# A change to a kernel

A Trainium2 kernel in raw Bass. Each change is traced through the code before it is run; then its result is given, and at the end why.

## The inputs

From the reference program:

~~~python
D_MODEL = 1024
BATCH = 1
SEQ = 256
DEPTH = 1
CHUNK = 64
Q_BLOCK = 128
EPS = 1e-6
FOX_HEADS = 4
FOX_DIM = 128
GDN_HEADS = 4
GDN_DK = 128
GDN_DV = 128
GDN_CONV = 4
SB_HEADS = 4
SB_DIM = 128
MEM_TOKENS = 256
MEM_HEADS = 4
MEM_DIM = 128
D_FF = 2816
FFN_CONV = 3
N_BRANCH = 3
FOX_W = FOX_HEADS * FOX_DIM
GDN_KW = GDN_HEADS * GDN_DK
GDN_VW = GDN_HEADS * GDN_DV
SB_W = SB_HEADS * SB_DIM
MEM_W = MEM_HEADS * MEM_DIM
IN_SPLITS = (
    FOX_W, FOX_W, FOX_W, FOX_HEADS,
    GDN_KW, GDN_KW, GDN_VW, GDN_HEADS, GDN_HEADS, GDN_VW,
    SB_W, SB_W, SB_W,
    N_BRANCH * D_MODEL,
)
N_IN = sum(IN_SPLITS)
RET_WIDTH = D_MODEL // 2
RET_HEADS = 4
RET_HEAD_DIM = RET_WIDTH // RET_HEADS
CONV_WIDTH = D_MODEL - RET_WIDTH
CONV_GROUPS = 8
CONV_K = 3
MIX_WIDTH = RET_WIDTH + CONV_WIDTH
IN_COLS = 4 * RET_WIDTH + 3 * CONV_WIDTH
CHUNK_2 = 128
ROPE_BASE = 10000.0
N_GROUPS = 8
EXPERTS_PER_GROUP = 8
N_EXPERTS = N_GROUPS * EXPERTS_PER_GROUP
TOP_K = 2
MOE_BLOCK = 128
def setup_inputs(seed=0):
    out = dict(first_inputs(seed))
    for name, value in second_inputs(seed + 1).items():
        if name != "x":
            out[name + "_2"] = value
    return out
def setup_inputs(seed=0):
    import zlib
    import numpy as np
    out = dict(_drawn_inputs(seed))
    spreads = {}
    factors = {'fox_qnorm': 5.192,
     'fox_knorm': 7.632,
     'gdn_onorm': 3.56,
     'gate_bias': 8.0,
     'norm_xq': 8.0,
     'norm_mem': 8.0,
     'mq_norm': 8.0,
     'mk_norm': 8.0,
     'ffn_conv_b': 4.565,
     'ret_gn_w_2': 5.577,
     'norm2_w_2': 3.207,
     'router_g_b_2': 8.0,
     'router_e_b_2': 8.0,
     'final_norm_w_2': 2.845}
    for name, (base, spread) in spreads.items():
        noise = np.random.default_rng([zlib.crc32(name.encode()), seed]).standard_normal(out[name].shape)
        drawn = base * np.exp(spread * noise) if base else spread * noise
        out[name] = __import__('jax').numpy.asarray(drawn.astype(out[name].dtype))
    for name, factor in factors.items():
        out[name] = (out[name] * factor).astype(out[name].dtype)
    return out
~~~

## The kernel

This version passes the check below. Parts that the changes do not touch are left out, as marked.

~~~python
from contextlib import ExitStack
import numpy as np
import concourse.bass as bass
from concourse import mybir
ALU = mybir.AluOpType
ACT = mybir.ActivationFunctionType
F32 = mybir.dt.float32
I32 = mybir.dt.int32
BF16 = mybir.dt.bfloat16
F32R = mybir.dt.float32r
AX = mybir.AxisListType.X
P = 128
T = 256
TT = T // P
D = 1024
DC = D // P
# ... lines 17 to 20 left out
E = 64
CAP = 32
GROUP = 4
NG = E // GROUP
MAXPASS = T // CAP
EPS = 1e-6
SCALE = P ** -0.5
NEG = -1e30
ROWS_W = 64 + H
SLOT = 4096
UNIT = 2048
RAW = 5
HIGH = 3
def columns(*parts):
    at, n = {}, 0
    for name, width in parts:
        at[name] = slice(n, n + width)
# ... lines 38 to 44 stand in the diff
C2, NC2 = columns(("rot", P), ("cosq", T), ("sinq", T), ("cosk", T), ("sink", T), ("decay", H * 384))
SM, NSM = columns(("norm_mix", DC), ("norm_xq", DC), ("norm_mem", DC), ("norm_ffn", DC), ("norm1", DC),
                  ("norm2", DC), ("final", DC), ("fox_q", 1), ("fox_k", 1), ("gdn_o", 1), ("mq", 1), ("mk", 1),
                  ("ret_gn", H), ("gate_b", 3 * DC), ("gdn_conv", 48), ("ffn_conv", 6 * FC), ("ffn_b", 2 * FC),
                  ("conv2", 12), ("rows", 3))
UNITS = [f"{_w}{_u}" for _w in ("gq", "gk", "gv", "gz", "fq", "fk", "fv", "sq", "sk", "sv") for _u in range(2)]
for _b in "acb":
    UNITS += [f"g{_b}00", f"g{_b}01", f"o{_b}_0", f"g{_b}10", f"g{_b}11", f"o{_b}_1"]
# ... lines 53 to 58 left out
def program(nc, c1_in, c2_in, sm_in, rb_in, x_in, mem_in, dense_in, rows_w_in, router_w_in, final_w_in, experts_in, out):
    with ExitStack() as ctx:
        sems = {}
        def sem(name):
            if name not in sems:
                sems[name] = ctx.enter_context(nc.semaphore(name))
            return sems[name]
# ... lines 66 to 68 left out
        psum = ctx.enter_context(nc.psum_tensor("psum", [P, 8, 512], F32))
        warm_out = ctx.enter_context(nc.sbuf_tensor("warm_out", [P, 16], F32))
        n_iter_i = ctx.enter_context(nc.sbuf_tensor("n_iter_i", [P, 1], I32))
        def half(v, w=T):
            return v.rearrange("p (a b) -> p a b", b=w)
        def placed(name, at, shape, dtype=F32):
# ... lines 75 to 77 left out
        def rounded(name, at, *shape):
            return placed(name, at, shape, F32R)
        def carve(stage, at, *parts):
            tensors = {}
            for name, *shape in parts:
                tensors[name] = placed(f"{stage}_{name}", at, shape)
# ... lines 84 to 93 left out
        B, LATE = carve("all", RINGS_END, ("c1", NC1), ("sm", NSM), ("rb", 72), ("x", DC, T), ("h", DC, T), ("h_lo", DC, T),
                        ("sq", DC, T))
        c1, sm, rb, x, h, sq = (B[k] for k in ("c1", "sm", "rb", "x", "h", "sq"))
# ... lines 97 to 133 left out
        X, X_END = carve("x", LATE, ("lg", TT, 72), ("one_g", TT, 8), ("el", TT, E), ("r", TT, 64),
                     ("gate", TT, E), ("member", TT, E), ("rank", TT, E), ("htok", TT, D), ("s", TT, GROUP * CAP),
                     ("sg", TT, GROUP * P), ("xt", DC, P), ("sil", P), ("act", P), ("actT", P), ("yb", T),
                     ("scat", T), ("count", 80))
        X["zero"] = placed("x_zero", X_END, (P,), BF16)
# ... lines 139 to 144 left out
        def C(name, rows=P, lo=0, n=None, base=0):
            s = C1[name]
            n = s.stop - s.start if n is None else n
            return c1[base:base + rows, s.start + lo:s.start + lo + n]
# ... lines 149 to 151 left out
        ident = C("ident")
        class Banks:
            def __init__(self, name, banks):
                self.banks, self.name, self.units = banks, name, {}
            def fill(self, pe, unit):
                n = len(self.units)
                self.units[unit] = n
                b, use = n % len(self.banks), n // len(self.banks)
                if use:
                    pe.wait_ge(sem(f"{self.name}_empty{b}"), use)
                return psum[:, self.banks[b], :]
            def filled(self, ins, unit):
                ins.then_inc(sem(f"{self.name}_full{self.units[unit] % len(self.banks)}"), 1)
            def skip(self, pe, unit):
                self.fill(pe, unit)
                b = self.units[unit] % len(self.banks)
                pe.sem_inc(sem(f"{self.name}_full{b}"), 1)
                pe.sem_inc(sem(f"{self.name}_empty{b}"), 1)
            def full(self, unit):
                n = self.units[unit]
                return sem(f"{self.name}_full{n % len(self.banks)}"), n // len(self.banks) + 1
            def wait(self, eng, unit):
                n = self.units[unit]
                eng.wait_ge(*self.full(unit))
                return psum[:, self.banks[n % len(self.banks)], :]
            def release(self, eng, unit):
                eng.sem_inc(sem(f"{self.name}_empty{self.units[unit] % len(self.banks)}"), 1)
            def emptied(self, ins, unit):
                ins.then_inc(sem(f"{self.name}_empty{self.units[unit] % len(self.banks)}"), 1)
        proj = Banks("proj", (0, 1, 2, 3))
        aux = Banks("aux", (4, 5, 6, 7))
        GU_BANK = (6, 4)
# ... lines 184 to 191 left out
        expert_dn = [E_W[f"dn{j}"] for j in range(GROUP)]
# ... lines 193 to 199 left out
        LATER = 2
# ... lines 201 to 223 left out
        def _(pe):
# ... lines 225 to 368 left out
            def pv(name, hd, ready, pt, v):
                ps = aux.fill(pe, f"{name}{hd}")
                pe.wait_ge(sem(ready), hd + 1)
                mm(ps[:, 0:T], v[:, 0, hd * P:(hd + 1) * P], pt[:, hd % 2, 0:T], start=True, stop=False,
                   skip_group_check=True)
                aux.filled(mm(ps[:, P:T], v[:, 1, hd * P:(hd + 1) * P], pt[:, hd % 2, T:384], start=False, stop=True,
                              skip_group_check=True), f"{name}{hd}")
# ... lines 376 to 383 left out
            def sb_sums(hd):
# ... lines 385 to 390 left out
                mm(ps[:, T:384], C("tri"), lk[:, T:384], start=False, stop=True,
                   skip_group_check=True).then_inc(sem("sb_sum"), 1)
# ... lines 393 to 482 left out
            def gate(b, hf, p):
# ... lines 484 to 486 left out
            def branch(b, src, ready, steps):
                steps = iter(steps)
# ... lines 489 to 577 left out
            def down(j):
                w = parts(f"D{j}", 2)
                ends = j == FC // 2 - 1
                steps = [(c, n) for c in range(2) for n in range(DC)]
# ... lines 582 to 645 left out
            def token_squares(*ks):
                for k in ks:
                    pe.wait_ge(sem("squares"), quarter("n2", k // 2) + (k == DC - 1))
                    for t in range(TT):
                        last = mm(ms_ps[:, t:t + 1], sq[:, k, t * P:(t + 1) * P], C("inv1024", n=1), start=(k == 0 and t == 0),
                                  stop=(k == DC - 1), skip_group_check=True)
                if k == DC - 1:
                    aux.filled(last, "ms_n2")
            def turn_h(*ks):
                for t in range(TT):
                    for k in ks:
                        hf, i = k // 4, k % 4
                        if i == 0:
                            htok_ps[t] = proj.fill(pe, f"htok{t}{hf}")
                        last = nc.tensor.transpose(htok_ps[t][:, i * P:(i + 1) * P], h[:, k, t * P:(t + 1) * P], ident)
                        if i == 3:
                            proj.filled(last, f"htok{t}{hf}")
# ... lines 663 to 679 left out
            token_squares(6)
            token_squares(7)
            router(7)
            turn_h(0, 1, 2, 3)
            turn_h(4, 5, 6, 7)
            def keep_x(*banks):
                for b in banks:
                    for t in range(TT):
# ... lines 688 to 697 stand in the diff
            ps = aux.fill(pe, "rank")
            mm(ps[:, 0:E], C("before"), X["member"][:, 0, :], start=True, stop=True)
            mm(ps[:, E:2 * E], C("ones", n=P), X["member"][:, 0, :], start=True, stop=False)
            aux.filled(mm(ps[:, E:2 * E], C("before"), X["member"][:, 1, :], start=False, stop=True), "rank")
            ps = aux.fill(pe, "count")
            mm(ps[:, 0:E], C("ones", n=P), X["member"][:, 0, :], start=True, stop=False)
            aux.filled(mm(ps[:, 0:E], C("ones", n=P), X["member"][:, 1, :], start=False, stop=True), "count")
            pe.wait_ge(sem("zeroed"), 1)
            def add_zeros(n):
# ... lines 707 to 718 stand in the diff
                    for s in range(4):
                        last = mm(half(psum[32 * s:32 * s + 32, GU_BANK[j % 2], 0:256], P),
                                  X["xt"][:, k, CAP * j:CAP * (j + 1)],
                                  expert_gu(j, k)[:, :, s * P:(s + 1) * P], start=(k == 0), stop=(k == DC - 1))
                    if first and j == 0 and k in (1, 3, 5):
                        last.then_inc(sem("gate_up"), 1)
# ... lines 725 to 738 stand in the diff
                    q = i * GROUP + (j + 1)
                    if j >= 2:
                        gate_up(i, j)
                    if j == 0:
                        pe.wait_ge(sem("places"), i + 1)
                    for t in range(TT):
                        last = nc.tensor.transpose(psum[:, 7, 256 + t * P:256 + (t + 1) * P],
                                                   X["sg"][:, t, j * P:(j + 1) * P], ident)
                    last.then_inc(sem("scatter"), 1)
                    pe.wait_ge(sem("e_act"), q)
                    nc.tensor.transpose(psum[:, GU_BANK[j % 2], 256:384], X["act"], ident).then_inc(sem("e_turned"), 1)
                    if j == 3:
                        add_zeros(16)
                    pe.wait_ge(sem("e_actT"), q)
                    pe.wait_ge(sem("scatter_kept"), q)
                    pe.wait_ge(sem(f"dn_loaded{j}"), (i + {0: 1, 1: 2, 2: 2, 3: 1}[j]) * 16)
                    for c in range(4):
                        if j == 3 and c == 2:
                            pe.wait_ge(sem("dn_loaded3_hi"), (i + 1) * 16)
                        for s in range(4):
                            last = mm(psum[32 * s:32 * s + 32, 7, 0:256], X["actT"][:, CAP * c:CAP * (c + 1)],
                                      expert_dn[j][:, c, s * T:(s + 1) * T], start=(c == 0), stop=(c == 3))
                    last.then_inc(sem("down"), 1)
                    pe.wait_ge(sem("e_y"), q)
                    for t in range(TT):
                        for s in range(4):
                            last = mm(psum[:, s, t * T:(t + 1) * T], X["scat"][32 * s:32 * s + 32, t * P:(t + 1) * P],
                                      X["yb"][32 * s:32 * s + 32, :], start=False, stop=False, skip_group_check=True)
            group_pass(0, True)
            pe.wait_ge(sem("n_iter"), 1)
            n_iter = pe.value_load(n_iter_i[0:1, 0:1], min_val=NG, max_val=NG * MAXPASS)
            with pe.Fori(1, n_iter) as i:
                group_pass(i)
            for b in range(4):
                last = mm(psum[:, b, 0:2], X["zero"][:, 0:P], X["zero"][:, 0:2], start=False, stop=True,
                          skip_group_check=True)
            last.then_inc(sem("moe_done"), 1)
        @block.scalar
        def _(act):
            chain = [0]
            ac = nc.scalar.activation
            def link(ins):
                chain[0] += 1
                ins.then_inc(sem("act_chain"), 1)
                act.wait_ge(sem("act_chain"), chain[0])
# ... lines 784 to 788 left out
            def root(unit, out, n=T, scale=1.0):
# ... lines 790 to 793 left out
                act.sem_inc(sem("root_ready"), 1)
            def squares(name, src, ready):
                for q in range(DC // 2):
                    act.wait_ge(*ready(q))
                    ac(sq[:, 2 * q:2 * q + 2, :], src[:, 2 * q:2 * q + 2, :], ACT.Square).then_inc(sem("squares"), 1)
            def high_parts(name, src, dst):
                for q in range(DC // 2):
                    act.wait_ge(sem("normed"), chunks(name, 2 * q + 1))
                    ac(dst[:, 2 * q:2 * q + 2, :], src[:, 2 * q:2 * q + 2, :], ACT.Copy).then_inc(sem("input_high"), 1)
            def gained_high(name, src, ready, gain, dst):
                for k in range(DC):
                    if k % 2 == 0:
                        act.wait_ge(*ready(k // 2))
                    ac(dst[:, k, :], src[:, k, :], ACT.Copy, scale=S_(gain, k)).then_inc(sem("gained_high"), 1)
            w_next = [0]
            def ahead(name, n=HIGH):
                while w_next[0] <= min(ORDER[name] + n, LAST):
# ... lines 811 to 814 left out
                    ac(high(w), raw[:, place(w), :], ACT.Copy).then_inc(sem("w_high"), 1)
# ... lines 816 to 821 left out
            def first_high(hf):
                c = slice(hf * UNIT // 2, (hf + 1) * UNIT // 2)
                act.wait_ge(sem("first_half_loaded") if hf == 0 else loaded(UNITS[0])[0], 16)
                ac(high(UNITS[0])[:, c], raw[:, place(UNITS[0]), c], ACT.Copy).then_inc(sem("w_high"), 1)
            for hf in range(2):
                act.wait_ge(sem(f"x_loaded{hf}"), 16)
                for k in range(hf * DC // 2, (hf + 1) * DC // 2):
                    ac(m_gained[0][:, k, :], x[:, k, :], ACT.Copy, scale=S_("norm_mix", k)).then_inc(sem("gained_high"), 1)
# ... lines 830 to 861 left out
            ac(rw[64:64 + H, 5, :], rw[64:64 + H, 4, :], ACT.Ln, bias=1.0).then_inc(sem("rows_ln"), 1)
# ... lines 863 to 882 left out
            ac(rw[64:64 + H, 1, :], rw[64:64 + H, 1, :], ACT.Exp).then_inc(sem("gdn_rows"), 1)
# ... lines 884 to 889 left out
            ac(A["tok"][:, :, 12:16], A["tok"][:, :, 0:4], ACT.Exp).then_inc(sem("gdn_egc"), 1)
            for q in range(2):
                ps = aux.wait(act, f"decay{q}")
                ac(A["eg"][:, 2 * q:2 * q + 2, :], half(ps), ACT.Exp).then_inc(sem("gdn_eg"), 1)
            ahead("fk1")
            for un in range(2 * H):
                act.wait_ge(sem("gdn_expo"), un + 1)
                ac(A["t"][:, un, :], A["t"][:, un, :], ACT.Exp).then_inc(sem("gdn_dt"), 1)
# ... lines 898 to 915 left out
            def sb_evac(u):
# ... lines 917 to 924 left out
                act.sem_inc(sem("sb_qkv"), 1)
# ... lines 926 to 944 left out
            def solve_evac(lv, t):
# ... lines 946 to 954 left out
                act.sem_inc(sem("gdn_xx"), 1)
            def softmax_exp(buf, st, pre, hd, spans):
                act.wait_ge(sem(f"{pre}_max"), hd + 1)
                for t, (lo, n) in enumerate(spans):
                    last = ac(buf[:, hd % 2, lo:lo + n], buf[:, hd % 2, lo:lo + n], ACT.Exp,
                              bias=st[:, 8 * (hd % 2) + 2 + t:8 * (hd % 2) + 3 + t],
                              accum_out=st[:, 8 * (hd % 2) + 4 + t:8 * (hd % 2) + 5 + t])
                last.then_inc(sem(f"{pre}_exp"), 1)
            FSP = ((0, P), (P, T))
            def turned(name, hd, buf, n, done):
# ... lines 965 to 967 left out
                act.sem_inc(sem(done), 1)
            steps = iter([*[lambda: None] * LATER, lambda: softmax_exp(A["s"], A["st"], "fox", 0, FSP),
# ... lines 970 to 987 left out
            for t in range(TT):
# ... lines 989 to 992 left out
                act.sem_inc(sem("gdn_w"), 1)
            def sb_log(hd):
# ... lines 995 to 1002 left out
                ac(w, w, ACT.Ln, bias=1.0).then_inc(sem("sb_ln"), 1)
            def sb_exp(hd):
                act.wait_ge(sem("sb_s"), hd + 1)
                ac(A["pt"][:, hd % 2, :], A["s"][:, hd % 2, :], ACT.Exp).then_inc(sem("sb_a"), 1)
            ng = [0]
            def gates(b, hf, p):
# ... lines 1009 to 1014 left out
                for i in range(2):
                    br = "abc".index(b)
                    last = ac(A["gsb"][:, n % 2, i * T:(i + 1) * T], ps[:, i, :], ACT.Sigmoid,
                              bias=S_("gate_b", br * DC + hf * 4 + 2 * p + i))
                link(last)
                proj.release(act, f"g{b}{hf}{p}")
                act.sem_inc(sem("gate"), 1)
# ... lines 1022 to 1053 left out
            def mem_keys(u):
# ... lines 1055 to 1058 left out
                act.sem_inc(sem("mem_sq_k"), 2)
# ... lines 1060 to 1067 left out
            for u in range(2):
# ... lines 1069 to 1072 left out
                act.sem_inc(sem("mem_sq_q"), 2)
# ... lines 1074 to 1080 left out
            def mem_exp(hd):
# ... lines 1082 to 1090 left out
                act.sem_inc(sem("mem_exp"), 1)
# ... lines 1092 to 1144 left out
            def turn_raw(nm, u):
# ... lines 1146 to 1148 left out
                act.sem_inc(sem("raw_qk"), 1)
# ... lines 1150 to 1159 left out
            for u in range(2):
# ... lines 1161 to 1168 left out
                act.sem_inc(sem("ret_vraw"), 1)
                ahead(f"v2{u}")
            def ret_out(hd):
# ... lines 1172 to 1176 left out
                act.sem_inc(sem("ret_o"), 1)
            for u in range(2):
# ... lines 1179 to 1181 left out
                act.sem_inc(sem("conv_gc"), 1)
# ... lines 1183 to 1195 left out
            for u in range(2):
                act.wait_ge(sem("conv_in"), u + 1)
                for i in range(2):
                    ch = 2 * u + i
                    last = ac(R["cat"][:, H + ch, :], R["gc"][:, ch, :], ACT.Copy, scale=S_("conv2", 3 * ch + 2))
                last.then_inc(sem("conv_tap"), 1)
            for u in range(2):
                ps = proj.wait(act, f"gb2{u}")
                link(ac(R["gb"][:, 2 * u:2 * u + 2, :], half(ps), ACT.Copy))
                proj.release(act, f"gb2{u}")
                act.sem_inc(sem("conv_gb"), 1)
                ahead(f"gb2{u}")
            for u in range(2):
# ... lines 1209 to 1211 left out
                act.sem_inc(sem("ret_g"), 1)
# ... lines 1213 to 1223 left out
            ac(X["count"][:, 20:22], ps[:, 0:2], ACT.Sqrt, bias=C("eps")).then_inc(sem("n2_root"), 1)
            act.wait_ge(sem("n2_factor"), 1)
            def keep_htok(hf):
                for t in range(TT):
                    ps = proj.wait(act, f"htok{t}{hf}")
                    ac(X["htok"][:, t, hf * 512:(hf + 1) * 512], ps, ACT.Copy,
                       scale=X["count"][:, 22 + t:23 + t]).then_inc(sem("htok"), 1)
            keep_htok(0)
            keep_htok(1)
            warm(ACT.Exp)
            act.wait_ge(sem("group_max"), 1)
            for t in range(TT):
                last = ac(X["r"][:, t, 8:16], X["lg"][:, t, 0:8], ACT.Exp, bias=X["r"][:, t, 1:2],
# ... lines 1237 to 1247 stand in the diff
                    ac(X["sil"], psum[:, GU_BANK[j % 2], 0:P], ACT.Silu).then_inc(sem("e_silu"), 1)
                    act.wait_ge(sem("scatter"), q)
# ... lines 1250 to 1256 stand in the diff
                group_pass(i)
            warm(ACT.Sqrt)
            act.wait_ge(sem("moe_done"), 1)
            for t in range(TT):
                last = ac(tok_sq[:, t, :, :], psum[:, 0:4, t * T:(t + 1) * T], ACT.Square, accum_out=tok_st[:, t:t + 1])
            link(last)
            ac(tok_st[:, 2:4], tok_st[:, 0:2], ACT.Sqrt, scale=1.0 / D, bias=C("eps")).then_inc(sem("root_ready"), 1)
        @block.vector
        def _(dve):
            V = nc.vector
            chain = [0]
            def link(ins):
                chain[0] += 1
                ins.then_inc(sem("dve_chain"), 1)
                dve.wait_ge(sem("dve_chain"), chain[0])
# ... lines 1272 to 1276 left out
            def normalise(name, src, dst, gain, parts=None):
                rs = sq[:, 0, :]
                inverse_root(rs)
                def low_part(q):
                    c = slice(2 * q, 2 * q + 2)
                    dve.wait_ge(sem("input_high"), quarter(name, q))
                    V.tensor_tensor(parts[1][:, c, :], dst[:, c, :], parts[0][:, c, :].bitcast(F32),
                                    ALU.subtract).then_inc(sem("input_low"), 1)
                for k in range(DC):
                    last = V.scalar_tensor_tensor(dst[:, k, :], src[:, k, :], S_(gain, k), rs, ALU.mult, ALU.mult)
# ... lines 1287 to 1291 left out
            def split(high_part, low_part, src):
                link(V.tensor_copy(high_part, src))
                return V.tensor_tensor(low_part, src, high_part.bitcast(F32), ALU.subtract)
            H_PARTS = (h_high, h_low)
            def gained_low(name, src, gain, parts, k):
                dve.wait_ge(sem("gained_high"), gained(name, k))
                V.scalar_tensor_tensor(parts[1][:, k, :], src[:, k, :], S_(gain, k), parts[0][:, k, :].bitcast(F32),
                                       ALU.mult, ALU.subtract).then_inc(sem("gained_low"), 1)
# ... lines 1300 to 1306 left out
            def lows(name, n=0):
                while w_next[0] <= min(ORDER[name] + n, LAST):
                    w = UNITS[w_next[0]]
                    dve.wait_ge(sem("w_high"), w_next[0] + 2)
                    V.tensor_tensor(low(w), raw[:, place(w), :], high(w).bitcast(F32),
                                    ALU.subtract).then_inc(sem("w_low"), 1)
# ... lines 1313 to 1316 left out
            def first_low(hf):
                c = slice(hf * UNIT // 2, (hf + 1) * UNIT // 2)
                dve.wait_ge(sem("w_high"), hf + 1)
                V.tensor_tensor(low(UNITS[0])[:, c], raw[:, place(UNITS[0]), c], high(UNITS[0])[:, c].bitcast(F32),
                                ALU.subtract).then_inc(sem("w_low"), 1)
# ... lines 1322 to 1333 left out
            for nm, first in (("gq", 0), ("gk", H), ("gv", 2 * H)):
                for u in range(2):
                    ps = half(proj.wait(dve, f"{nm}{u}"))
                    if nm == "gq":
# ... lines 1338 to 1340 left out
                        dve.sem_inc(sem("up_scaled"), 1)
# ... lines 1342 to 1369 left out
            dve.sem_inc(sem("fox_c"), 1)
            link(V.tensor_tensor_scan(rw[64:64 + H, 0, :], C("reset", H, base=64), rw[64:64 + H, 4, :], 0.0, ALU.mult, ALU.add))
            g4 = half(rw[64:64 + H, 0, :], CHUNK)
            V.tensor_tensor(half(rw[64:64 + H, 1, :], CHUNK),
                            g4[:, :, CHUNK - 1:CHUNK].broadcast_to([H, T // CHUNK, CHUNK]), g4,
                            ALU.subtract).then_inc(sem("gdn_tail"), 1)
# ... lines 1376 to 1390 left out
            dve.sem_inc(sem("gdn_cols"), 1)
# ... lines 1392 to 1437 left out
            def first_t(t):
                dve.wait_ge(sem("gdn_xx"), t + 1)
                c = slice(t * H, (t + 1) * H)
                V.tensor_tensor(A["t"][:, c, :], ident.rearrange("p (a b) -> p a b", a=1).broadcast_to([P, H, P]),
                                A["xx"][:, c, :], ALU.subtract).then_inc(sem("gdn_t"), 1)
            def solve_sub(lv, t, nm):
                ps = half(aux.wait(dve, f"{nm}{lv}{t}"), P)
                o = A[nm][:, t * H:(t + 1) * H, :]
                src = ident.rearrange("p (a b) -> p a b", a=1).broadcast_to([P, H, P]) if lv == 0 else o
                link(V.tensor_tensor(o, src, ps, ALU.subtract))
                aux.release(dve, f"{nm}{lv}{t}")
                dve.sem_inc(sem(f"gdn_{nm}"), 1)
# ... lines 1450 to 1470 left out
            def head_out(unit, hd, dst, done):
# ... lines 1472 to 1474 left out
                dve.sem_inc(sem(done), 1)
            FSP = ((0, P), (P, T))
# ... lines 1477 to 1479 left out
            steps = iter([*[lambda: None] * LATER, lambda: fmax(0), lambda: (fmax(1), fnorm(0)), lambda: fnorm(1), lambda: fout(0),
# ... lines 1481 to 1507 left out
            def state(n):
# ... lines 1509 to 1518 left out
                dve.sem_inc(sem("gdn_state"), 1)
            def vnew(n):
# ... lines 1521 to 1525 left out
                dve.sem_inc(sem("gdn_vnew"), 1)
            def sb_keep(hd):
# ... lines 1528 to 1531 left out
                V.tensor_tensor(s, s, C("sb_neg"), ALU.mult).then_inc(sem("sb_lk"), 1)
            def sb_masked(hd):
# ... lines 1534 to 1537 left out
                dve.sem_inc(sem("sb_s"), 1)
            ng = [0]
            def mix(b, hf, p):
# ... lines 1541 to 1543 left out
                dve.wait_ge(sem("gate"), n + 1)
# ... lines 1545 to 1557 left out
                dve.sem_inc(sem("gate_used"), 1)
# ... lines 1559 to 1579 left out
            def residual(names, n=0):
                for nm in names:
# ... lines 1582 to 1585 left out
                    dve.sem_inc(sem("x_added"), 1)
# ... lines 1587 to 1638 left out
            def scaled(c):
# ... lines 1640 to 1642 left out
                dve.sem_inc(sem("up_scaled"), 1)
# ... lines 1644 to 1646 left out
            def taps(c):
# ... lines 1648 to 1658 left out
                dve.sem_inc(sem("ffn_conv"), 1)
# ... lines 1660 to 1675 left out
            for b in range(4):
# ... lines 1677 to 1680 left out
                dve.sem_inc(sem("x_added"), 1)
# ... lines 1682 to 1692 left out
            def rotary(nm):
                cos, sin = (R["c2"][:, C2[f"{f}{nm}"]].rearrange("p (a b) -> p a b", a=1).broadcast_to([P, 2, T])
                            for f in ("cos", "sin"))
                for q in range(2):
# ... lines 1697 to 1702 left out
                    dve.sem_inc(sem("ret_qk"), 1)
# ... lines 1704 to 1716 left out
            def ret_decay(hd):
# ... lines 1718 to 1723 left out
                dve.sem_inc(sem("ret_p"), 1)
# ... lines 1725 to 1729 left out
            def conv_in(u):
# ... lines 1731 to 1735 left out
                dve.sem_inc(sem("conv_in"), 1)
# ... lines 1737 to 1785 left out
            for i in range(2):
                ps = proj.wait(dve, f"o211_{i}")
                link(V.tensor_tensor(x[:, 6 + i, :], x[:, 6 + i, :], ps[:, 0:T], ALU.add))
                proj.release(dve, f"o211_{i}")
                dve.sem_inc(sem("o211_added"), 1)
                n2_gained(6 + i)
            link(V.memset(X["zero"], 0.0))
            dve.sem_inc(sem("zeroed"), 1)
            lg, r = X["lg"], X["r"]
            dve.wait_ge(sem("n2_root"), 1)
            link(V.reciprocal(X["count"][:, 22:24], X["count"][:, 20:22]))
            aux.release(dve, "ms_n2")
            dve.sem_inc(sem("n2_factor"), 1)
            dve.wait_ge(sem("late_consts_loaded"), 48)
            for t in range(TT):
# ... lines 1801 to 1842 stand in the diff
                    last = V.tensor_tensor(half(X["s"][:, t, :], CAP),
                                           C("slots").rearrange("p (a b) -> p a b", a=1).broadcast_to([P, GROUP, CAP]),
                                           rk.rearrange("p (a b) -> p a b", b=1).broadcast_to([P, GROUP, CAP]),
                                           ALU.is_equal)
                last.then_inc(sem("placed"), 1)
            def gated(g0):
                for t in range(TT):
                    gt = X["gate"][:, t, bass.ds(g0, GROUP)]
                    s = X["s"][:, t, :].rearrange("p (a r c) -> p a r c", a=GROUP, r=1).broadcast_to([P, GROUP, 4, CAP])
                    last = V.tensor_tensor(X["sg"][:, t, :].rearrange("p (a r c) -> p a r c", a=GROUP, r=4), s,
                                           gt.rearrange("p (a r c) -> p a r c", r=1, c=1).broadcast_to([P, GROUP, 4, CAP]),
                                           ALU.mult)
# ... lines 1855 to 1861 stand in the diff
                                 ALU.is_lt, ALU.mult))
            link(V.tensor_reduce(X["count"][:, 1:2], X["count"][:, 8:8 + MAXPASS - 1], AX, ALU.add))
            link(V.tensor_scalar(X["count"][:, 1:2], X["count"][:, 1:2], float(NG), None, ALU.add))
# ... lines 1865 to 1891 stand in the diff
                    V.tensor_tensor(X["act"], X["sil"], psum[:, GU_BANK[j % 2], P:2 * P], ALU.mult).then_inc(sem("e_act"), 1)
                    dve.wait_ge(sem("down"), q)
                    V.tensor_copy(X["yb"], psum[:, 7, 0:256]).then_inc(sem("e_y"), 1)
                g0 = ((i + 1) % NG) * GROUP
                dve.wait_ge(sem("places"), i + 1)
# ... lines 1897 to 1903 stand in the diff
                group_pass(i)
            dve.wait_ge(sem("moe_done"), 1)
            dve.wait_ge(sem("final_w_loaded"), 16)
            inverse_root(tok_st[:, 2:4])
            for t in range(TT):
                for hf in range(2):
                    c = slice(hf * 512, (hf + 1) * 512)
                    V.scalar_tensor_tensor(half(tok_out[:, t, c]), psum[:, 2 * hf:2 * hf + 2, t * T:(t + 1) * T],
# ... lines 1912 to 1914 left out
        def _(sp):
# ... lines 1916 to 1921 left out
            def load_part(e, at, n, dst, landed):
                sp.dma_start(dst, experts_in[bass.ds(e, 1), :, at:at + n].rearrange("a p w -> p (a w)")
# ... lines 1924 to 1926 left out
            def load_early(j, first):
                n = EARLY_GU[j] * 1024
                g = E_W[f"gu{j}"].rearrange("p c g f -> p (c g f)")
                if first:
# ... lines 1931 to 1943 left out
            for n, name in enumerate(UNITS):
# ... lines 1945 to 1948 left out
                if n == 2:
                    sp.dma_start(c1[:, 0:C1_EARLY], c1_in[:, 0:C1_EARLY]).then_inc(sem("consts_loaded"), 16)
                if n == 3:
                    sp.dma_start(A["rows_w"], rows_w_in).then_inc(sem("late_consts_loaded"), 16)
                    sp.dma_start(c1[:, C1_EARLY:], c1_in[:, C1_EARLY:]).then_inc(sem("late_consts_loaded"), 16)
# ... lines 1954 to 1997 left out
            def load_next(e, i, j):
                sp.wait_ge(sem("gate_up"), i * GROUP + j)
# ... lines 2000 to 2004 left out
                sp.wait_ge(sem("down"), i * GROUP + (j - 3))
# ... lines 2006 to 2012 left out
            for j in range(1, GROUP):
                load_next(GROUP + j, 1, j)
            sp.wait_ge(sem("n_iter"), 1)
            n_iter = sp.value_load(n_iter_i[0:1, 0:1], min_val=NG, max_val=NG * MAXPASS)
            with sp.Fori(2, n_iter) as i:
                for j in range(GROUP):
                    load_next(sp.snap((i % NG) * GROUP + j), i, j)
            sp.wait_ge(sem("gate_up"), n_iter * GROUP + 3)
# ... lines 2021 to 2026 left out
def constants():
    i = np.arange(P)
    c1 = np.zeros((P, NC1), np.float32)
    def put(c, at, name, v):
        c[:, at[name]] = v
    put(c1, C1, "ident", np.eye(P))
    put(c1, C1, "ones", 1.0)
    put(c1, C1, "inv128", 1.0 / P)
    put(c1, C1, "inv1024", 1.0 / D)
    put(c1, C1, "tri", i[:, None] >= i[None, :])
    put(c1, C1, "before", i[:, None] < i[None, :])
    causal = np.where(i[None, :] <= i[:, None], 0.0, NEG)
    put(c1, C1, "fox_mask", np.concatenate([causal, np.zeros((P, P)), causal], 1))
# ... lines 2040 to 2042 left out
    put(c1, C1, "sb_neg", np.where(ok, -1.0, 0.0))
    put(c1, C1, "sb_mask", np.where(ok, 0.0, NEG))
    same = i[:, None] // CHUNK == i[None, :] // CHUNK
    put(c1, C1, "chunk_mask", np.where(same & (i[None, :] >= i[:, None]), 0.0, NEG))
    lv = []
    for s in LEVELS:
        lv.append((i[:, None] // (2 * s) == i[None, :] // (2 * s)) & (i[:, None] // s % 2 == 0) & (i[None, :] // s % 2 == 1))
    put(c1, C1, "levels", np.concatenate(lv, 1))
    for hd in range(H):
# ... lines 2052 to 2058 stand in the diff
    c2 = np.zeros((P, NC2), np.float32)
    hf = P // 2
    rot = np.zeros((P, P))
    rot[i[:hf] + hf, i[:hf]] = -1.0
    rot[i[:hf], i[:hf] + hf] = 1.0
    put(c2, C2, "rot", rot)
    inv = (np.float32(10000.0) ** (-np.arange(hf, dtype=np.float32) / np.float32(hf))).astype(np.float32)
    ang = (np.arange(T, dtype=np.float32)[None, :] * inv[:, None]).astype(np.float32)
    cos, sin = np.tile(np.cos(ang), (2, 1)), np.tile(np.sin(ang), (2, 1))
    put(c2, C2, "cosq", cos * SCALE)
    put(c2, C2, "sinq", sin * SCALE)
    put(c2, C2, "cosk", cos)
    put(c2, C2, "sink", sin)
    for hd in range(H):
        lg = np.log1p(-(2.0 ** (-5.0 - hd)))
        rel = (i[None, :] - i[:, None]).astype(np.float64)
        diag = np.where(rel >= 0, np.exp(lg * np.maximum(rel, 0)), 0.0)
        off = np.exp(lg * (rel + P))
        o = C2["decay"].start + hd * 384
        c2[:, o:o + 384] = np.concatenate([diag, off, diag], 1)
    return c1, c2
def kernel(**inputs):
# ... lines 2081 to 2083 left out
    f32 = np.float32
# ... lines 2085 to 2088 left out
    c1, c2 = constants()
    sm = np.zeros((P, NSM), f32)
    def put(name, v):
        sm[:, SM[name]] = v
    for name, key in (("norm_mix", "norm_mix"), ("norm_xq", "norm_xq"), ("norm_mem", "norm_mem"), ("norm_ffn", "norm_ffn"),
# ... lines 2094 to 2096 left out
        put(name, chunks(a[key].reshape(-1)))
# ... lines 2098 to 2166 left out
~~~

## The check

Each version is built for the chip and then run in the instruction-level simulator with its race detector on. The run must end, and the outputs must be finite and agree with the reference within bounds. A version can fail by a data race, a semaphore race, a deadlock, NaN or inf, wrong values, a read of memory that it has not written, or a refusal by the build. The simulator fills memory that was never written with NaN and refuses most reads of bytes that still belong to an earlier tile.

## Change 1, to the kernel above

~~~diff
--- before.py
+++ after.py
@@ -38,7 +38,7 @@
         n += width
     return at, n
 C1, NC1 = columns(("ident", P), ("ones", 256), ("inv1024", P), ("eps", 1), ("before", P), ("slots", CAP),
-                  ("first", E), ("steps", MAXPASS - 1),
+                  ("outranks", E), ("steps", MAXPASS - 1),
                   ("inv128", P), ("tri", P), ("fox_mask", 384), ("sb_neg", 384), ("sb_mask", 384), ("chunk_mask", P),
                   ("levels", P * len(LEVELS)), ("sel", H * 256), ("negsel", H * P), ("reset", T))
 C1_EARLY = C1["inv128"].start
@@ -688,10 +688,13 @@
                         for i in range(2):
                             o = t * T + i * P
                             last = mm(psum[:, b, o:o + P], x[:, 2 * b + i, t * P:(t + 1) * P], ident, start=(o == 0),
-                                      stop=False, skip_group_check=True)
+                                      stop=False, is_transpose=True, skip_group_check=True)
                     last.then_inc(sem("x_kept"), 1)
+            bank_of = {name: proj.banks[proj.units[name] % 4] for name in ("htok00", "htok10", "htok01", "htok11")}
+            pe.wait_ge(sem("htok"), 2)
+            keep_x(bank_of["htok00"], bank_of["htok10"])
             pe.wait_ge(sem("htok"), 4)
-            keep_x(0, 1, 2, 3)
+            keep_x(bank_of["htok01"], bank_of["htok11"])
             pe.wait_ge(sem("member"), 1)
             while len(aux.units) % 4 != 2:
                 aux.skip(pe, f"not_for_ranks{len(aux.units)}")
@@ -707,12 +710,24 @@
                 for z in range(n):
                     mm(psum[:, z % 4, 0:P], X["zero"][:, 0:P], X["zero"][:, 0:P], start=False, stop=False,
                        skip_group_check=True)
+            def gather(c):
+                for t in range(TT):
+                    last = mm(psum[:, 4 + c // 4, (c % 4) * P:(c % 4 + 1) * P], X["htok"][:, t, c * P:(c + 1) * P],
+                              X["s"][:, t, :], start=(t == 0), stop=(t == TT - 1))
+                return last
+            def gather_pair(q):
+                gather(2 * q)
+                gather(2 * q + 1).then_inc(sem("xt_lo" if q < 2 else "xt_hi"), 1)
             def gate_up(i, j, first=False):
                 loads = {0: 2 if first else 5, 1: 4, 2: 2, 3: 1}[j]
                 pe.wait_ge(sem(f"gu_loaded{j}"), (i + loads) * 16)
                 for k in range(DC):
-                    if j == 0 and k == DC // 2:
-                        pe.wait_ge(sem("xt_hi_kept"), i + 1)
+                    if first and k % 2 == 0:
+                        if k:
+                            gather_pair(k // 2 + 1) if k < DC - 2 else None
+                        pe.wait_ge(sem("xt_lo_kept" if k < DC // 2 else "xt_hi_kept"), k // 2 % 2 + 1)
+                    elif j == 0 and k == DC // 2:
+                        pe.wait_ge(sem("xt_hi_kept"), i + 2)
                     if j == 3 and k == DC // 2:
                         add_zeros(24)
                         pe.wait_ge(sem("gu_loaded3_hi"), (i + 1) * 16)
@@ -725,14 +740,16 @@
                 last.then_inc(sem("gate_up"), 1)
             def group_pass(i, first=False):
                 pe.wait_ge(sem("placed"), i + 1)
-                for c in range(DC):
-                    for t in range(TT):
-                        last = mm(psum[:, 4 + c // 4, (c % 4) * P:(c % 4 + 1) * P], X["htok"][:, t, c * P:(c + 1) * P],
-                                  X["s"][:, t, :], start=(t == 0), stop=(t == TT - 1))
-                    if c == 3:
-                        last.then_inc(sem("xt_lo"), 1)
-                last.then_inc(sem("xt_hi"), 1)
-                pe.wait_ge(sem("xt_lo_kept"), i + 1)
+                if first:
+                    gather_pair(0)
+                    gather_pair(1)
+                else:
+                    for c in range(DC):
+                        last = gather(c)
+                        if c == 3:
+                            last.then_inc(sem("xt_lo"), 1)
+                    last.then_inc(sem("xt_hi"), 1)
+                    pe.wait_ge(sem("xt_lo_kept"), i + 2)
                 gate_up(i, 0, first)
                 gate_up(i, 1)
                 for j in range(GROUP):
@@ -1237,11 +1254,23 @@
                           accum_out=X["r"][:, t, 2:3])
             last.then_inc(sem("group_exp"), 1)
             act.wait_ge(sem("expert_max"), 1)
-            ac(X["r"][:, :, 6:7], X["r"][:, :, 5:6], ACT.Exp).then_inc(sem("expert_exp"), 1)
+            for t in range(TT):
+                last = ac(X["r"][:, t, 40:48], X["r"][:, t, 32:40], ACT.Exp, bias=X["r"][:, t, 4:5])
+            last.then_inc(sem("expert_exp"), 1)
+            def keep_xt(q):
+                nm = "xt_lo" if q < 2 else "xt_hi"
+                act.wait_ge(sem(nm), q % 2 + 1)
+                ac(X["xt"][:, 2 * q:2 * q + 2, :], half(psum[:, 4 + q // 2, q % 2 * T:(q % 2 + 1) * T], P),
+                   ACT.Copy).then_inc(sem(f"{nm}_kept"), 1)
+            keep_xt(0)
+            keep_xt(1)
             warm(ACT.Silu)
-            def group_pass(i):
-                act.wait_ge(sem("xt_lo"), i + 1)
-                ac(X["xt"][:, 0:4, :], half(psum[:, 4, :], P), ACT.Copy).then_inc(sem("xt_lo_kept"), 1)
+            keep_xt(2)
+            keep_xt(3)
+            def group_pass(i, first=False):
+                if not first:
+                    act.wait_ge(sem("xt_lo"), i + 2)
+                    ac(X["xt"][:, 0:4, :], half(psum[:, 4, :], P), ACT.Copy).then_inc(sem("xt_lo_kept"), 1)
                 for j in range(GROUP):
                     q = i * GROUP + (j + 1)
                     act.wait_ge(sem("gate_up"), q + 3)
@@ -1250,7 +1279,7 @@
                     ac(X["scat"], psum[:, 7, 256:512], ACT.Copy).then_inc(sem("scatter_kept"), 1)
                     act.wait_ge(sem("e_turned"), q)
                     ac(X["actT"], psum[:, GU_BANK[j % 2], 256:384], ACT.Copy).then_inc(sem("e_actT"), 1)
-            group_pass(0)
+            group_pass(0, True)
             act.wait_ge(sem("n_iter"), 1)
             n_iter = act.value_load(n_iter_i[0:1, 0:1], min_val=NG, max_val=NG * MAXPASS)
             with act.Fori(1, n_iter) as i:
@@ -1801,42 +1830,42 @@
                 ps = aux.wait(dve, f"router{t}")
                 link(V.scalar_tensor_tensor(lg[:, t, :], ps[:, 0:72], X["count"][:, 22 + t:23 + t], rb, ALU.mult, ALU.add))
                 aux.release(dve, f"router{t}")
+            def ahead_of(out, values):
+                pairs = X["sg"][:, :, 0:64].rearrange("p t (a b) -> p t a b", b=8)
+                other = values.rearrange("p t (a b) -> p t a b", a=1).broadcast_to([P, TT, 8, 8])
+                own = values.rearrange("p t (a b) -> p t a b", b=1).broadcast_to([P, TT, 8, 8])
+                link(V.tensor_tensor(pairs, other, own, ALU.subtract))
+                outranks = C("outranks").rearrange("p (t a b) -> p t a b", t=1, b=8).broadcast_to([P, TT, 8, 8])
+                link(V.tensor_tensor(pairs, pairs, outranks, ALU.is_ge))
+                link(V.tensor_reduce(out, pairs, AX, ALU.add))
+            def by_group(v):
+                return v.rearrange("p t (a b) -> p t a b", b=8)
+            one_g = X["one_g"].rearrange("p t (a b) -> p t a b", b=1).broadcast_to([P, TT, 8, 8])
+            ahead_of(r[:, :, 16:24], lg[:, :, 0:8])
+            link(V.tensor_scalar(X["one_g"], r[:, :, 16:24], 0.5, None, ALU.is_lt))
+            link(V.tensor_tensor(by_group(X["el"]), by_group(lg[:, :, 8:72]), one_g, ALU.mult))
+            link(V.tensor_reduce(r[:, :, 32:40], X["el"].rearrange("p t (g e) -> p t e g", e=8), AX, ALU.add))
+            ahead_of(r[:, :, 48:56], r[:, :, 32:40])
+            link(V.tensor_scalar(r[:, :, 56:64], r[:, :, 48:56], 1.5, None, ALU.is_lt))
+            def times_group(out, values):
+                return V.tensor_tensor(by_group(out), one_g, values.rearrange("p t (a b) -> p t a b", a=1).broadcast_to(
+                    [P, TT, 8, 8]), ALU.mult)
+            times_group(X["member"], r[:, :, 56:64]).then_inc(sem("member"), 1)
             link(V.tensor_reduce(r[:, :, 0:1], lg[:, :, 0:8], AX, ALU.max))
-            link(V.tensor_scalar(r[:, :, 1:2], r[:, :, 0:1], -1.0, None, ALU.mult))
-            dve.sem_inc(sem("group_max"), 1)
-            def first_of_max(dst, src, top):
-                for t in range(TT):
-                    last = V.scalar_tensor_tensor(r[:, t, 16:24], src[:, t, :], r[:, t, top:top + 1], C("first", n=8),
-                                                  ALU.is_ge, ALU.mult)
-                link(last)
-                link(V.tensor_reduce(r[:, :, 24:25], r[:, :, 16:24], AX, ALU.max))
-                for t in range(TT):
-                    last = V.tensor_scalar(dst[:, t, :], r[:, t, 16:24], r[:, t, 24:25], None, ALU.is_equal)
-                link(last)
-            first_of_max(X["one_g"], lg[:, :, 0:8], 0)
-            for t in range(TT):
-                oh = X["one_g"][:, t, :].rearrange("p (a b) -> p a b", b=1).broadcast_to([P, 8, 8])
-                last = V.tensor_tensor(half(X["el"][:, t, :], 8), half(lg[:, t, 8:72], 8), oh, ALU.mult)
-            link(last)
-            for t in range(TT):
-                last = V.tensor_reduce(r[:, t, 32:40], X["el"][:, t, :].rearrange("p (g e) -> p e g", e=8), AX, ALU.add)
-            link(last)
+            V.tensor_scalar(r[:, :, 1:2], r[:, :, 0:1], -1.0, None, ALU.mult).then_inc(sem("group_max"), 1)
             link(V.tensor_reduce(r[:, :, 3:4], r[:, :, 32:40], AX, ALU.max))
-            first_of_max(r[:, :, 40:48], r[:, :, 32:40], 3)
-            for t in range(TT):
-                last = V.scalar_tensor_tensor(r[:, t, 32:40], r[:, t, 40:48], NEG, r[:, t, 32:40], ALU.mult, ALU.add)
-            link(last)
-            link(V.tensor_reduce(r[:, :, 4:5], r[:, :, 32:40], AX, ALU.max))
-            first_of_max(r[:, :, 48:56], r[:, :, 32:40], 4)
-            V.tensor_tensor(r[:, :, 5:6], r[:, :, 4:5], r[:, :, 3:4], ALU.subtract).then_inc(sem("expert_max"), 1)
-            link(V.tensor_tensor(r[:, :, 56:64], r[:, :, 40:48], r[:, :, 48:56], ALU.add))
-            for t in range(TT):
-                oh = X["one_g"][:, t, :].rearrange("p (a b) -> p a b", b=1).broadcast_to([P, 8, 8])
-                ee = r[:, t, 56:64].rearrange("p (a b) -> p a b", a=1).broadcast_to([P, 8, 8])
-                last = V.tensor_tensor(half(X["member"][:, t, :], 8), oh, ee, ALU.mult)
-            last.then_inc(sem("member"), 1)
+            V.tensor_scalar(r[:, :, 4:5], r[:, :, 3:4], -1.0, None, ALU.mult).then_inc(sem("expert_max"), 1)
             ps = aux.wait(dve, "rank")
-            link(V.scalar_tensor_tensor(X["rank"], half(ps[:, 0:2 * E], E), 2.0 * T, X["member"], ALU.add, ALU.mult))
+            def ranked(g0, n):
+                return V.scalar_tensor_tensor(X["rank"][:, :, g0:g0 + n], half(ps[:, 0:2 * E], E)[:, :, g0:g0 + n], 2.0 * T,
+                                              X["member"][:, :, g0:g0 + n], ALU.add, ALU.mult)
+            link(ranked(0, GROUP))
+            def placed_at(rk, n):
+                return V.tensor_tensor(X["s"].rearrange("p t (a b) -> p t a b", b=CAP),
+                                       C("slots").rearrange("p (t a b) -> p t a b", t=1, a=1).broadcast_to([P, TT, n, CAP]),
+                                       rk.rearrange("p t (a b) -> p t a b", b=1).broadcast_to([P, TT, n, CAP]), ALU.is_equal)
+            placed_at(X["rank"][:, :, 0:GROUP], GROUP).then_inc(sem("placed"), 1)
+            link(ranked(GROUP, E - GROUP))
             def places(g0):
                 for t in range(TT):
                     rk = X["rank"][:, t, bass.ds(g0, GROUP)]
@@ -1855,7 +1884,6 @@
                     rk = X["rank"][:, t, bass.ds(g0, GROUP)]
                     last = V.tensor_scalar(rk, rk, -float(CAP), None, ALU.add)
                 last.then_inc(sem("places"), 1)
-            places(0)
             ps = aux.wait(dve, "count")
             link(V.tensor_reduce(X["count"][:, 0:1], ps[:, 0:E], AX, ALU.max))
             link(V.tensor_scalar(X["count"][:, 8:8 + MAXPASS - 1], C("steps"), X["count"][:, 0:1], float(NG),
@@ -1865,27 +1893,18 @@
             V.tensor_copy(n_iter_i[:, :], X["count"][:, 1:2]).then_inc(sem("n_iter"), 1)
             dve.wait_ge(sem("group_exp"), 1)
             dve.wait_ge(sem("expert_exp"), 1)
-            link(V.tensor_scalar(r[:, :, 7:8], r[:, :, 6:7], 1.0, None, ALU.add))
-            link(V.tensor_tensor(r[:, :, 7:8], r[:, :, 7:8], r[:, :, 2:3], ALU.mult))
+            link(V.tensor_tensor(r[:, :, 40:48], r[:, :, 40:48], r[:, :, 56:64], ALU.mult))
+            link(V.tensor_reduce(r[:, :, 6:7], r[:, :, 40:48], AX, ALU.add))
+            link(V.tensor_tensor(r[:, :, 7:8], r[:, :, 6:7], r[:, :, 2:3], ALU.mult))
             link(V.reciprocal(r[:, :, 7:8], r[:, :, 7:8]))
-            link(V.tensor_tensor(r[:, :, 6:7], r[:, :, 6:7], r[:, :, 7:8], ALU.mult))
-            for t in range(TT):
-                last = V.tensor_scalar(r[:, t, 40:48], r[:, t, 40:48], r[:, t, 7:8], None, ALU.mult)
-            link(last)
-            for t in range(TT):
-                last = V.scalar_tensor_tensor(r[:, t, 40:48], r[:, t, 48:56], r[:, t, 6:7], r[:, t, 40:48],
-                                              ALU.mult, ALU.add)
-            link(last)
-            for t in range(TT):
-                oh = X["one_g"][:, t, :].rearrange("p (a b) -> p a b", b=1).broadcast_to([P, 8, 8])
-                ee = r[:, t, 40:48].rearrange("p (a b) -> p a b", a=1).broadcast_to([P, 8, 8])
-                last = V.tensor_tensor(half(X["gate"][:, t, :], 8), oh, ee, ALU.mult)
-            link(last)
+            link(V.tensor_tensor(r[:, :, 40:48], r[:, :, 40:48], r[:, :, 7:8].broadcast_to([P, TT, 8]), ALU.mult))
+            link(times_group(X["gate"], r[:, :, 40:48]))
             dve.wait_ge(sem("placed"), 1)
             gated(0)
-            def group_pass(i):
-                dve.wait_ge(sem("xt_hi"), i + 1)
-                V.tensor_copy(X["xt"][:, 4:8, :], half(psum[:, 5, :], P)).then_inc(sem("xt_hi_kept"), 1)
+            def group_pass(i, first=False):
+                if not first:
+                    dve.wait_ge(sem("xt_hi"), i + 2)
+                    V.tensor_copy(X["xt"][:, 4:8, :], half(psum[:, 5, :], P)).then_inc(sem("xt_hi_kept"), 1)
                 for j in range(GROUP):
                     q = i * GROUP + (j + 1)
                     dve.wait_ge(sem("e_silu"), q)
@@ -1897,7 +1916,7 @@
                 places(g0)
                 dve.wait_ge(sem("placed"), i + 2)
                 gated(g0)
-            group_pass(0)
+            group_pass(0, True)
             dve.wait_ge(sem("n_iter"), 1)
             n_iter = dve.value_load(n_iter_i[0:1, 0:1], min_val=NG, max_val=NG * MAXPASS)
             with dve.Fori(1, n_iter) as i:
@@ -2052,7 +2071,8 @@
         c1[i % 32 == hd, C1["sel"].start + hd * 256:C1["sel"].start + (hd + 1) * 256] = 1.0
         c1[i % 32 == hd, C1["negsel"].start + hd * P:C1["negsel"].start + (hd + 1) * P] = -1.0
     put(c1, C1, "slots", 2 * T + np.arange(CAP)[None, :])
-    put(c1, C1, "first", E - np.arange(E)[None, :])
+    n = np.arange(E)
+    put(c1, C1, "outranks", np.where(n % 8 < n // 8, 0.0, np.finfo(np.float32).tiny)[None, :])
     put(c1, C1, "reset", (np.arange(T) % CHUNK != 0)[None, :])
     put(c1, C1, "steps", CAP * np.arange(1, MAXPASS)[None, :])
     put(c1, C1, "eps", EPS)
~~~

### Trace

1. The diff in order.
 - Constants: column "first" becomes "outranks", same width E.
 - PE keep_x: `is_transpose=True`, run in two halves over the htok banks after htok 2 and 4 (banks 0-3, `x_kept`).
 - PE gather: `gather`, `gather_pair`; banks 4 and 5; `xt_lo`, `xt_hi`, `xt_lo_kept`, `xt_hi_kept` now count two each in the first pass.
 - ACT: expert exp over r 32:40 into 40:48, bias r 4:5; `keep_xt(0..3)`.
 - DVE: routing by pair counts with scratch in `sg`; `ranked` split into columns 0:4 and 4:64; `placed` raised between them; `places(0)` removed; gates from masked exponentials; the first pass drops its xt copy.
 - constants(): the fill of "outranks".

2. Constant table. The threshold is 0.0 where n%8 < n//8, else tiny. In `ahead_of`, a is own and b is other, so n = 8a+b: an earlier b ties and counts, a later one must be strictly larger, and b = a gives 0 >= tiny, which is false. Own count 0 marks the first maximum. The width is unchanged, so C1_EARLY does not move.

3. keep_x. turn_h fills htok00, htok10, then htok01, htok11: four consecutive proj units, so four distinct banks. ACT's keep_htok(0) increments htok twice, once after reading each of the first two banks; PE then overwrites only those while ACT reads the other two. Transposes at o = 0, 128, 256, 384 fill the bank, with start only at o = 0. Do later `start=False` scatter matmuls add to the transposed x? The Trainium skill's PSUM page says an fp32 transpose sets the written bits; its exception is for narrower outputs. x and ident are F32, so accumulation stands. The body of mm is left out, as are the users of `x_kept`; the total is still 4.

4. Router shapes. `pairs` is [P,2,8,8], three free dimensions, as the old `sg` multiply by [P,GROUP,4,CAP] already was. All inputs are in SBUF, and each dependent step goes through `link`. `sg` is written before it is read. `times_group(member)` is not linked, but the next DVE read of member is after `aux.wait(dve, "rank")`, and PE filled rank after `pe.wait_ge(sem("member"), 1)`. Ordered.

5. Gate values. Column 40:48 holds exp(v - max), multiplied by the mask 56:64, summed to 6, times the group sum in 2, then the reciprocal. The old form gave 1/((1+e2)·gs) and e2/((1+e2)·gs): the same numbers. ACT reads 32:40 and 4:5 after `expert_max`; DVE touches 40:48 only after `expert_exp`. Closed.

6. Counts of the new semaphores. First pass: PE raises xt_lo twice and xt_hi twice. The gate_up loop at k=0 waits xt_lo_kept 1; k=2 issues gather_pair(2) and waits xt_lo_kept 2; k=4 issues gather_pair(3) and waits xt_hi_kept 1; k=6 issues nothing and waits xt_hi_kept 2. ACT supplies them in order 0,1,2,3. Pass 1 waits i+2 = 3, met by one increment each. The last pass n_iter-1 waits n_iter+1, also reached. No deadlock here.

7. Does the gather of one pair conflict with ACT's read of another? PE runs `gather_pair(0)`, which writes bank 4 columns 0:256 and raises xt_lo to 1, and then at once `gather_pair(1)`, which writes bank 4 columns 256:512 on all 128 partitions. No wait stands between these two lines. ACT's keep_xt(0) waits only xt_lo >= 1 and reads `psum[:, 4, 0:256]`. So TensorE writes and ScalarE reads the same bank and all four quadrants, with nothing ordering them.

8. The columns differ, so is that harmless? The Trainium skill's PSUM page says that a TensorE write and a ScalarE access in one bank and quadrant collide even at disjoint columns, with an error and wrong read data. The old pass avoided this: all of bank 4 was gathered before xt_lo rose, and PE then moved to bank 5. The new code repeats the pattern in bank 5: after gather_pair(2) raises xt_hi to 1, PE waits xt_lo_kept 2, runs two k steps, then writes bank 5 columns 256:512 in gather_pair(3), without waiting for keep_xt(2), which comes after `warm(ACT.Silu)`.

9. The split `ranked`. The loop `while len(aux.units) % 4 != 2` puts unit "rank" at index 2 of (4,5,6,7), bank 6, and "count" in bank 7. DVE reads bank 6 for columns 0:4 and 64:68, then raises `placed`, then `ranked(GROUP, E - GROUP)` reads bank 6 again, columns 4:64 and 68:128. What keeps PE off bank 6 until then? After placed 1, PE gathers, waits gu_loaded0 and xt_lo_kept 1, and gate_up(0,0) writes `psum[32*s:..., GU_BANK[0], 0:256]`, which is bank 6.

10. xt_lo_kept comes from ACT, whose waits there are expert_max and xt_lo, both raised without the second `ranked`. That instruction's own increment is dve_chain, on which only DVE waits. No printed wait orders the read before the matmul writing the same addresses. The SP lines behind gu_loaded0 are left out. Previously the whole rank read was linked before `placed`, so this order has been lost. It is a second race, on overlapping bytes, though DVE has a long lead in time.

11. Other places. Bank 7: the count read precedes gated(0), whose tail raises `places`, and PE waits places before its transposes into bank 7. `X["s"]` for group 1: DVE no longer waits xt_hi, but e_silu for all four j follows gate_up, which follows the gathers on PE. The next pass's gather into bank 4 is behind `placed`, which DVE raises after its last bank 4 product. These hold.

12. Weighing: values and counts come out right. The first fault met is in bank 4, where PE starts gather_pair(1) directly behind the increment that lets ACT read the same bank; no schedule is held apart by a wait. The bank 6 read after `placed` is an unordered overlap of actual bytes shortly after. The forecast is an unordered PSUM access, most likely reported in the first expert group's gather or first gate_up.

Verdict before the run: it fails with a data race (chance of passing: 6 in 100).

### Result

The version failed with a data race.

~~~text
PsumBankConflict: PSUM bank conflict (core 0): Activation READ(psum) and the earlier PE WRITE(psum) both use PSUM bank 4, partitions 0-31, and nothing orders them: the earlier instruction is PE instruction #5447 and engine Activation is only synchronized with PE instructions through #5443.
Prior Instruction I-6260 :  PE Matmult out=[dt.float32@psum_set+2432:[[4096, 128], [1, 128]]] in=[dt.float32@x_s_152_set+128:[[256, 128], [1, 128]], dt.float32@x_htok_151_set+1408:[[2048, 128], [1, 128]]] start_tensor_calc=False stop_tensor_calc=True tile_size=(128, 128) tile_position=(0, 0)  update:S[xt_lo]++1
Current Instruction I-8317 : ACT Activation wait:S[xt_lo]>=1 out=[dt.float32@x_xt_154_set:[[1024, 128], [1, 256]]] in=[dt.float32@psum_set+2048:[[4096, 128], [1, 256]], 0, 1, 0] func=ActivationFunctionType.Copy  update:S[xt_lo_kept]++1
~~~

## Trying a fix

Step 7 found it: PE #5447 (psum offset 2432 = 4·512 + 384) ends `gather_pair(1)`; ACT's `keep_xt(0)`, at 2048, knows only #5443, the end of `gather_pair(0)`. Alternating banks 4 and 5 cures this and step 8's bank 5; steps 9 and 10's bank 6 needs a wait.

~~~diff
--- before.py
+++ after.py
@@ -711,12 +711,12 @@
                     mm(psum[:, z % 4, 0:P], X["zero"][:, 0:P], X["zero"][:, 0:P], start=False, stop=False,
                        skip_group_check=True)
-            def gather(c):
+            def gather(c, bank):
                 for t in range(TT):
-                    last = mm(psum[:, 4 + c // 4, (c % 4) * P:(c % 4 + 1) * P], X["htok"][:, t, c * P:(c + 1) * P],
+                    last = mm(psum[:, bank, (c % 4) * P:(c % 4 + 1) * P], X["htok"][:, t, c * P:(c + 1) * P],
                               X["s"][:, t, :], start=(t == 0), stop=(t == TT - 1))
                 return last
             def gather_pair(q):
-                gather(2 * q)
-                gather(2 * q + 1).then_inc(sem("xt_lo" if q < 2 else "xt_hi"), 1)
+                gather(2 * q, 4 + q % 2)
+                gather(2 * q + 1, 4 + q % 2).then_inc(sem("xt_lo" if q < 2 else "xt_hi"), 1)
             def gate_up(i, j, first=False):
                 loads = {0: 2 if first else 5, 1: 4, 2: 2, 3: 1}[j]
@@ -744,7 +744,9 @@
                     gather_pair(0)
                     gather_pair(1)
+                    n = aux.units["rank"]
+                    pe.wait_ge(sem(f"aux_empty{n % len(aux.banks)}"), n // len(aux.banks) + 1)
                 else:
                     for c in range(DC):
-                        last = gather(c)
+                        last = gather(c, 4 + c // 4)
                         if c == 3:
                             last.then_inc(sem("xt_lo"), 1)
@@ -1261,5 +1263,5 @@
                 nm = "xt_lo" if q < 2 else "xt_hi"
                 act.wait_ge(sem(nm), q % 2 + 1)
-                ac(X["xt"][:, 2 * q:2 * q + 2, :], half(psum[:, 4 + q // 2, q % 2 * T:(q % 2 + 1) * T], P),
+                ac(X["xt"][:, 2 * q:2 * q + 2, :], half(psum[:, 4 + q % 2, q % 2 * T:(q % 2 + 1) * T], P),
                    ACT.Copy).then_inc(sem(f"{nm}_kept"), 1)
             keep_xt(0)
@@ -1867,4 +1869,5 @@
             placed_at(X["rank"][:, :, 0:GROUP], GROUP).then_inc(sem("placed"), 1)
             link(ranked(GROUP, E - GROUP))
+            aux.release(dve, "rank")
             def places(g0):
                 for t in range(TT):
~~~

Pairs 0 and 1 use banks 4 and 5. Pair 2 reuses bank 4 behind `xt_lo_kept` 1, pair 3 bank 5 behind `xt_lo_kept` 2, and `gate_up(0, 1)` enters bank 4 behind `xt_hi_kept` 2. The release after the second `ranked` lets PE enter bank 6 only once DVE has read it; that count assumes one release per earlier unit. A hidden fault in the new routing or in left-out lines remains possible, but the printed orders close. Chance of passing: 85 in 100.

The patched version passed the check.

The run confirms that the patched version passes the check; it was not run on a chip. The patch cures the fault in banks 4 and 5 and keeps the early gathers and the split `ranked`. Its bank 6 hunk was not tested alone. In return the first `gate_up` now waits for the second `ranked`, which may still overlap the first two gather pairs.

## Why change 1 failed

The rule that decides the case is on the Trainium skill's PSUM page: two engines on one bank and 32-partition quadrant must be ordered, whatever the columns. Before the change all of bank 4 was gathered before `xt_lo` rose, and `placed` followed the whole `rank` read. A chip would be harmed where the accesses overlap in time: the page reports `PSUM_COLLISION` and wrong read data.

The trace in hindsight. The forecast before the run was right, and step 7 decided it. The message settles step 8's question about disjoint columns. The failing run stopped before step 8's bank 5 repeat, and `4 + q % 2` removes that as well. The second race, steps 9 and 10, was never reported by a run; the patched version orders it with `aux.release(dve, "rank")` and a PE wait on that bank's `aux_empty` count. Step 10 left the SP lines behind `gu_loaded0` open, so that this race had no order at all rests on lines not printed, and its remark on DVE's lead is a guess.

To carry over. When work on a PSUM bank is split so that another engine starts there after the first part, check that the rest goes to a different bank or a different 32-partition quadrant, or is ordered with that engine by a wait; disjoint columns of one bank and quadrant are not enough.
